# A change to a kernel

A Trainium2 kernel in Tile for eight cores. Each change is traced through the code before it is run; then its result is given, and at the end why.

## The inputs

From the reference program:

~~~python
D_MODEL = 1024
BATCH = 1
SEQ = 1024
DEPTH = 2
MIX_WIDTH = D_MODEL
POOL_WIDTH = D_MODEL // 4
SG_WIDTH = D_MODEL // 4
SB_WIDTH = D_MODEL // 2
POOL_WINDOWS = (2, 4, 8, 16)
N_POOL_GROUPS = len(POOL_WINDOWS)
POOL_GW = POOL_WIDTH // N_POOL_GROUPS
CHUNK = 128
SG_HEADS = 4
SG_HD = SG_WIDTH // SG_HEADS
SB_HD = 64
SB_HEADS = SB_WIDTH // SB_HD
Q_BLOCK = 128
IN_COLS = POOL_WIDTH + 2 * SG_WIDTH + 3 * SB_WIDTH
D_FF = 4 * D_MODEL
EPS = 1e-6
kernel_name = "hybrid_pool_sgmlp_stickbreak_block"
_drawn_inputs = setup_float32
def setup_float32(seed: int = 0) -> dict:
    key = jax.random.key(0)
    ks = jax.random.split(key, 16)
    f32 = jnp.float32
    nrm = lambda k, shape, s: jax.random.normal(k, shape, f32) * s
    return {
        "x": jax.random.normal(ks[0], (BATCH, SEQ, D_MODEL), f32),
        "norm1": 1.0 + nrm(ks[1], (DEPTH, D_MODEL), 0.02),
        "w_in": nrm(ks[2], (DEPTH, D_MODEL, IN_COLS), D_MODEL ** -0.5),
        "pool_w": nrm(ks[3], (DEPTH, N_POOL_GROUPS, POOL_GW, POOL_GW), POOL_GW ** -0.5),
        "pool_scale": 1.0 + nrm(ks[4], (DEPTH, POOL_WIDTH), 0.02),
        "sg_norm": 1.0 + nrm(ks[5], (DEPTH, SG_WIDTH), 0.02),
        "sg_w": nrm(ks[6], (DEPTH, SG_HEADS, CHUNK, CHUNK), 0.5 * CHUNK ** -0.5),
        "sg_b": 1.0 + nrm(ks[7], (DEPTH, SG_HEADS, CHUNK), 0.1),
        "w_out": nrm(ks[8], (DEPTH, MIX_WIDTH, D_MODEL), MIX_WIDTH ** -0.5),
        "norm2": 1.0 + nrm(ks[9], (DEPTH, D_MODEL), 0.02),
        "w_up": nrm(ks[10], (DEPTH, D_MODEL, D_FF), D_MODEL ** -0.5),
        "w_down": nrm(ks[11], (DEPTH, D_FF, D_MODEL), 0.5 * D_FF ** -0.5),
        "final_norm": 1.0 + nrm(ks[12], (D_MODEL,), 0.02),
    }
def setup_float32(seed=0):
    import zlib
    import numpy as np
    out = dict(_drawn_inputs(seed))
    spreads = {}
    factors = {'norm1': 3.154, 'pool_scale': 6.15, 'sg_norm': 8.0, 'norm2': 4.087, 'final_norm': 2.892}
    for name, (base, spread) in spreads.items():
        noise = np.random.default_rng([zlib.crc32(name.encode()), seed]).standard_normal(out[name].shape)
        drawn = base * np.exp(spread * noise) if base else spread * noise
        out[name] = __import__('jax').numpy.asarray(drawn.astype(out[name].dtype))
    for name, factor in factors.items():
        out[name] = (out[name] * factor).astype(out[name].dtype)
    return out
def setup_inputs():
    return {k: jnp.asarray(v).astype(jnp.bfloat16) for k, v in setup_float32(0).items()}
~~~

## The kernel

This version passes the check below. Lines that stand in the diff are not repeated here, as marked.

~~~python
import numpy as np
import ml_dtypes
import concourse.bass as bass
from concourse import mybir
from concourse.masks import make_identity
from contextlib import ExitStack
A = mybir.ActivationFunctionType
O = mybir.AluOpType
BF = mybir.dt.bfloat16
F32 = mybir.dt.float32
I32 = mybir.dt.int32
G = [list(range(8))]
D = 1024
EPS = 1e-6
POOL_W = (2, 4, 8, 16)
RSQRT_MAGIC = 0x5F3759DF
def input_shard_spec():
    c = ("core_a", "core_b", "hbm")
    return {
        "w_up": (None, None, c),
        "w_down": (None, c, None),
        "sg_w": (None, None, "hbm", None),
        "sg_b": (None, None, "hbm"),
    }
def _tables():
    tab = np.zeros((8, 128, 516), np.float32)
    s = np.concatenate([np.arange(64), np.arange(-32, 0)])[:, None]
    t = np.arange(64)[None, :]
    for c in range(8):
        for h in range(2):
            for i, w in enumerate(POOL_W):
                cnt = np.minimum(t + 64 * c + 512 * h + 1, w)
                tab[c, 0:96, 256 * h + 64 * i:256 * h + 64 * i + 64] = ((t - s >= 0) & (t - s < w)) / cnt - (t == s)
        tab[c, :, 512] = c % 2
        tab[c, :, 513] = 1 - c % 2
        tab[c, :, 514] = (np.arange(128) // 64) == c % 2
    return tab.astype(ml_dtypes.bfloat16).reshape(8 * 128, 516)
def kernel(tc, ins, outs):
    nc = tc.nc
    out = outs[0]
    tab_d = nc.inline_tensor(_tables(), name="tab")
    pid = nc.sync.partition_id()
    vpid = nc.vector.partition_id()
    with ExitStack() as st:
        cst = st.enter_context(tc.sbuf_pool(name="cst", bufs=1))
        wp = st.enter_context(tc.sbuf_pool(name="wp", bufs=1))
# ... lines 47 to 57 stand in the diff
        r0 = 0
        for nm, n in (("norm1", 16), ("norm2", 16), ("pool_scale", 4)):
# ... lines 60 to 92 stand in the diff
        nc.gpsimd.memset(dmask[:], 0.0)
        nc.gpsimd.affine_select(out=dmask[:], in_=dmask[:], compare_op=O.is_ge, fill=-30000.0,
                                base=-1, pattern=[[-1, 128]], channel_multiplier=1)
        zeros = cst.tile([128, 1], BF, name="zeros")
# ... lines 97 to 102 stand in the diff
        p = ps("t", BF)
        for k in range(8):
            nc.tensor.transpose(p[:, 128 * k:128 * k + 128], x0[:, 128 * k:128 * k + 128], ident[:])
        for h in range(2):
            nc.vector.tensor_copy(xT[h][:], p[:].rearrange("p (k t) -> p k t", k=8)[:, :, 64 * h:64 * h + 64])
        p = ps("s", BF)
        nc.tensor.transpose(p[:, 0:44], vecs[:], ident[0:44, 0:44])
        vT = cst.tile([128, 44], F32, name="vT")
        nc.vector.tensor_copy(vT[:], p[:, 0:44])
        g1 = [vT[:, 8 * l:8 * l + 8] for l in range(2)]
        g2 = [vT[:, 16 + 8 * l:24 + 8 * l] for l in range(2)]
        psc = [vT[:, 32 + 2 * l:34 + 2 * l] for l in range(2)]
        gf = vT[:, 36:44]
        par = cst.tile([128, 4], F32, name="par")
        nc.vector.tensor_copy(par[:], tab[:, 512:516])
        gsg, pw, sgb, sgT = [], [], [], []
        def small_params(l):
            t = cst.tile([64, 256], BF, name=f"gsg{l}")
            nc.scalar.dma_start(out=t[:], in_=ins["sg_norm"][l:l + 1, :].broadcast_to([64, 256]))
            gsg.append(t)
            t = cst.tile([128, 2, 128], BF, name=f"pw{l}")
            nc.vector.memset(t[:], 0.0)
            for e in range(2):
                nc.scalar.dma_start(out=t[64 * e:64 * e + 64, :, 64 * e:64 * e + 64],
                                    in_=ins["pool_w"][l].rearrange("(j e) c d -> e c j d", e=2)[e])
            pw.append(t)
            t = cst.tile([128, 2, 64], BF, name=f"sgb{l}")
            for e in range(2):
                nc.scalar.dma_start(out=t[64 * e:64 * e + 64, :, :],
                                    in_=ins["sg_b"][l].rearrange("(j e) t -> e j t", e=2)[e].unsqueeze(0).broadcast_to([64, 2, 64]))
            sgb.append(t)
            raw = cst.tile([64, 4, 128], BF, name=f"sgw{l}", tag="sgw")
            nc.scalar.dma_start(out=raw[:], in_=ins["sg_w"][l].rearrange("h t s -> t h s"))
            cat = cst.tile([64, 4, 128], BF, name=f"sgc{l}", tag="sgc")
            tmp = cst.tile([64, 4, 64], BF, name=f"sgx{l}", tag="sgx")
            nc.vector.tensor_scalar(out=tmp[:], in0=raw[:, :, 0:64], scalar1=par[0:64, 1:2], scalar2=None, op0=O.mult)
            nc.vector.scalar_tensor_tensor(out=cat[:, :, 0:64], in0=raw[:, :, 64:128], scalar=par[0:64, 0:1], in1=tmp[:],
                                           op0=O.mult, op1=O.add)
            nc.vector.tensor_scalar(out=cat[:, :, 64:128], in0=raw[:, :, 0:64], scalar1=par[0:64, 0:1], scalar2=None, op0=O.mult)
            nc.gpsimd.affine_select(out=cat[:, :, 0:64], in_=cat[:, :, 0:64], compare_op=O.is_ge, fill=0.0, base=0,
                                    pattern=[[0, 4], [-1, 64]], channel_multiplier=1)
            p = ps("s", BF)
            for h in range(4):
                nc.tensor.transpose(p[:, 64 * h:64 * h + 64], cat[:, h, :], ident[0:64, 0:64])
            t = cst.tile([128, 4, 64], BF, name=f"sgT{l}")
# ... lines 148 to 295 stand in the diff
                a = st_[i]
# ... lines 297 to 420 stand in the diff
~~~

## The check

Each version is built for the chip and then run in the instruction-level simulator with its race detector on. The run must end, and the outputs must be finite and agree with the reference within bounds. A version can fail by a data race, a semaphore race, a deadlock, NaN or inf, wrong values, a read of memory that it has not written, or a refusal by the build. The simulator fills memory that was never written with NaN and refuses most reads of bytes that still belong to an earlier tile. Tile gives a tile its slot at its first write; tiles of one tag take their slots in the order in which the code first writes them, while other ready work may be reordered; a deadlock over slots is found when the kernel is built.

## Change 1, to the kernel above

~~~diff
--- before.py
+++ after.py
@@ -47,11 +47,11 @@
         sb = st.enter_context(tc.sbuf_pool(name="sb", bufs=2))
         at = st.enter_context(tc.sbuf_pool(name="at", bufs=3))
         pp = st.enter_context(tc.psum_pool(name="pp", bufs=1))
-        banks = {"f": 3, "z": 2, "t": 1, "s": 2}
+        banks = {"f": 2, "z": 2, "t": 1, "s": 3}
         def ps(tag, dtype=F32):
             n = 512 if dtype == F32 else 1024
             return pp.tile([128, n], dtype, tag=tag, name="ps_" + tag, bufs=banks[tag])
-        x0 = cst.tile([128, D], BF, name="x0")
+        x0 = sb.tile([128, D], BF, name="x0", tag="fo", bufs=1)
         for h in range(2):
             nc.sync.dma_start(out=x0[64 * h:64 * h + 64, :], in_=ins["x"][0][bass.ds(pid * 64 + 512 * h, 64), :])
         vecs = cst.tile([44, 128], BF, name="vecs")
@@ -60,33 +60,32 @@
             nc.scalar.dma_start(out=vecs[r0:r0 + n, :], in_=ins[nm][:, :].flatten().rearrange("(k p) -> k p", p=128))
             r0 += n
         nc.scalar.dma_start(out=vecs[36:44, :], in_=ins["final_norm"][:].rearrange("(k p) -> k p", p=128))
-        def load_w1(l):
-            w = {}
-            src = ins["w_in"][l].rearrange("(k p) c -> p k c", p=128)
-            for nm, parts in (("q", ((768, 512),)), ("k", ((1280, 512),)), ("v", ((1792, 512),)),
-                              ("va", ((512, 256), (0, 256))), ("u", ((256, 256),))):
-                t = wp.tile([128, 8, sum(n for _, n in parts)], BF, name="w" + nm)
-                o = 0
-                for c0, n in parts:
-                    for k0 in range(0, 8, 4):
-                        nc.sync.dma_start(out=t[:, k0:k0 + 4, o:o + n], in_=src[:, k0:k0 + 4, c0:c0 + n])
-                    o += n
-                w[nm] = t
-            return w
-        def load_w2(l):
-            w = {}
-            for nm, src, kk in (("o", "w_out", 8), ("up", "w_up", 8), ("dn", "w_down", 4)):
-                s = ins[src][l].rearrange("(k p) c -> p k c", p=128)
-                t = wp.tile([128, kk, s.shape[2]], BF, name="w" + nm)
-                step = kk // 4 if nm == "o" else kk // 2
+        SYNC = mybir.DependencyInfo(mybir.DependencyClass.Sync, mybir.DependencyReason.DATA)
+        W = [{}, {}]
+        PARTS = {"q": ("w_in", ((768, 512),), 2), "k": ("w_in", ((1280, 512),), 2), "v": ("w_in", ((1792, 512),), 2),
+                 "va": ("w_in", ((512, 256), (0, 256)), 4), "u": ("w_in", ((256, 256),), 4),
+                 "o": ("w_out", ((0, 1024),), 1), "up": ("w_up", ((0, 512),), 2), "dn": ("w_down", ((0, 1024),), 1)}
+        def load(l, nm, dep=None):
+            src, parts, step = PARTS[nm]
+            s = ins[src][l].rearrange("(k p) c -> p k c", p=128)
+            kk = s.shape[1]
+            t = W[l][nm] = wp.tile([128, kk, sum(n for _, n in parts)], BF, name="w" + nm)
+            o = 0
+            for c0, n in parts:
                 for k0 in range(0, kk, step):
-                    nc.sync.dma_start(out=t[:, k0:k0 + step, :], in_=s[:, k0:k0 + step, :])
-                w[nm] = t
-            return w
-        W = [load_w1(0)]
+                    d = nc.sync.dma_start(out=t[:, k0:k0 + step, o:o + n], in_=s[:, k0:k0 + step, c0:c0 + n])
+                    if last[0] is not None:
+                        tc.add_manual_dep(d.ins, last[0].ins.name, SYNC)
+                    yield
+                o += n
+        def loads(l, names):
+            for nm in names:
+                yield from load(l, nm)
+        last = [None]
+        for _ in loads(0, ("q", "k", "v")):
+            pass
         tab = cst.tile([128, 516], BF, name="tab_s")
         nc.scalar.dma_start(out=tab[:], in_=tab_d[bass.ds(nc.scalar.partition_id() * 128, 128), :])
-        W[0].update(load_w2(0))
         ident = cst.tile([128, 128], BF, name="ident")
         make_identity(nc, ident[:])
         dmask = cst.tile([128, 128], BF, name="dmask")
@@ -97,6 +96,15 @@
         nc.gpsimd.memset(zeros[:], 0.0)
         onesD = cst.tile([128, 128], BF, name="onesD")
         nc.vector.memset(onesD[:], 1.0 / D)
+        eps = []
+        for i, v in enumerate((EPS, EPS - float(ml_dtypes.bfloat16(EPS)))):
+            t = cst.tile([1, 128], BF, name=f"eps{i}")
+            nc.vector.memset(t[:], v)
+            eps.append(t)
+        one = cst.tile([1, 64], BF, name="one")
+        nc.vector.memset(one[:], 1.0)
+        onef = cst.tile([1, 1], F32, name="onef")
+        nc.vector.memset(onef[:], 1.0)
         mhalf = cst.tile([128, 1], F32, name="mhalf")
         nc.vector.memset(mhalf[:], -0.5)
         xT = [cst.tile([128, 8, 64], F32, name=f"xT{h}") for h in range(2)]
@@ -148,148 +156,189 @@
             nc.vector.tensor_copy(t[:].rearrange("p a b -> p (a b)"), p[:, 0:256])
             sgT.append(t)
         S = {}
+        CHAIN, SIDE, FILL = 0, 1, 2
+        def mm(*args, **kw):
+            last[0] = nc.tensor.matmul(*args, **kw)
         def bc(ap, n):
             return ap.unsqueeze(2).broadcast_to([128, 8, n])
-        def norm(H, g, nm, dtype=BF):
+        def pre(H, g, nm):
+            xg = sb.tile([128, 8, 64], BF, name="xg" + nm)
+            nc.vector.tensor_tensor(out=xg[:], in0=xT[H][:], in1=bc(g, 64), op=O.mult)
             sq = sb.tile([128, 8, 64], BF, name="sq")
             nc.scalar.activation(out=sq[:], in_=xT[H][:], func=A.Square)
+            return xg, sq
+        def stats(sq, nm):
             p = ps("s")
             for k in range(8):
-                nc.tensor.matmul(p[:, 0:64], lhsT=onesD[:], rhs=sq[:, k, :], start=(k == 0), stop=(k == 7))
-            xg = sb.tile([128, 8, 64], F32, name="xg")
-            nc.vector.tensor_tensor(out=xg[:], in0=xT[H][:], in1=bc(g, 64), op=O.mult)
-            ms = sb.tile([128, 64], F32, name="ms")
-            nc.vector.tensor_scalar(out=ms[:], in0=p[:, 0:64], scalar1=EPS, scalar2=None, op0=O.add)
-            yi = sb.tile([128, 64], I32, name="yi")
-            nc.vector.tensor_scalar(out=yi[:], in0=ms[:].bitcast(I32), scalar1=1, scalar2=None, op0=O.logical_shift_right)
+                mm(p[:, 0:64], lhsT=onesD[:], rhs=sq[:, k, :], start=(k == 0), stop=False)
+            for i in range(2):
+                mm(p[:, 0:64], lhsT=eps[i][:], rhs=one[:], start=False, stop=(i == 1))
             y = sb.tile([128, 64], F32, name="y")
-            nc.vector.tensor_scalar(out=y[:].bitcast(I32), in0=yi[:], scalar1=-1.0, scalar2=float(RSQRT_MAGIC), op0=O.mult, op1=O.add)
-            for it in range(3):
+            nc.vector.tensor_scalar(out=y[:].bitcast(I32), in0=p[:, 0:64].bitcast(I32), scalar1=-0.5, scalar2=float(RSQRT_MAGIC),
+                                    op0=O.mult, op1=O.add)
+            for it in range(2):
                 a = sb.tile([128, 64], F32, name="nwa")
                 nc.vector.tensor_tensor(out=a[:], in0=y[:], in1=y[:], op=O.mult)
-                nc.vector.scalar_tensor_tensor(out=a[:], in0=a[:], scalar=-0.5, in1=ms[:], op0=O.mult, op1=O.mult)
-                y2 = sb.tile([128, 64], F32, name="nwy")
+                nc.vector.scalar_tensor_tensor(out=a[:], in0=a[:], scalar=-0.5, in1=p[:, 0:64], op0=O.mult, op1=O.mult)
+                y2 = sb.tile([128, 64], F32, name="nwy" + (nm if it else ""))
                 nc.vector.scalar_tensor_tensor(out=y2[:], in0=a[:], scalar=1.5, in1=y[:], op0=O.add, op1=O.mult)
                 y = y2
-            hT = sb.tile([128, 8, 64], dtype, name="hT" + nm, tag="hT1" if nm == "f" else "hT" + nm)
-            nc.vector.tensor_tensor(out=hT[:], in0=xg[:], in1=y[:].unsqueeze(1).broadcast_to([128, 8, 64]), op=O.mult)
-            return hT
+            return y
+        def column(r, nm):
+            p = ps("s")
+            mm(p[0:64, 0:1], lhsT=r[0:1, :], rhs=onef[:], start=True, stop=True)
+            c = sb.tile([64, 1], F32, name="col" + nm)
+            nc.vector.tensor_copy(c[:], p[0:64, 0:1])
+            return c
         def L1(l, H):
             w = W[l]
-            hT = norm(H, g1[l], "1")
+            hT, sq = pre(H, g1[l], "1")
+            yield 0, 0.7, CHAIN
+            r = stats(sq, "1")
             src = sb.tile([64, 3, 8, 64], BF, name="src")
-            p1, p2 = ps("s"), ps("s")
-            for c, nm in enumerate("qkv"):
-                p = (p1, p1, p2)[c]
+            p1 = ps("s")
+            for c, nm in enumerate("qk"):
                 for j in range(4):
-                    o = p[:, 256 * (c % 2) + 64 * j:256 * (c % 2) + 64 * j + 64]
                     for k in range(8):
-                        nc.tensor.matmul(o, lhsT=w[nm][:, k, 128 * j:128 * j + 128], rhs=hT[:, k, :], start=(k == 0), stop=(k == 7))
-                if c == 0:
-                    continue
+                        mm(p1[:, 256 * c + 64 * j:256 * c + 64 * j + 64], lhsT=w[nm][:, k, 128 * j:128 * j + 128], rhs=hT[:, k, :],
+                           start=(k == 0), stop=(k == 7))
+            p2 = ps("s")
+            for j in range(4):
+                for k in range(8):
+                    mm(p2[:, 64 * j:64 * j + 64], lhsT=w["v"][:, k, 128 * j:128 * j + 128], rhs=hT[:, k, :],
+                       start=(k == 0), stop=(k == 7))
+            for p, c0, n in ((p1, 0, 2), (p2, 2, 1)):
                 for e in range(2):
-                    cc = slice(0, 2) if c == 1 else slice(2, 3)
-                    n = 2 if c == 1 else 1
-                    dst = src[:, cc].rearrange("p c (j e) t -> p c j e t", e=2)[:, :, :, e, :]
-                    s = p[64 * e:64 * e + 64, 0:256 * n].rearrange("p (c j t) -> p c j t", c=n, j=4)
-                    (nc.scalar.copy if e else nc.vector.tensor_copy)(dst, s)
-            qkv = sb.tile([64, 3, 8, 64], BF, name=f"qkv{H}", bufs=1)
+                    dst = src[:, c0:c0 + n].rearrange("p c (j e) t -> p (c j) e t", e=2)[:, :, e, :]
+                    nc.vector.tensor_tensor(out=dst, in0=p[64 * e:64 * e + 64, 0:256 * n].rearrange("p (a t) -> p a t", t=64),
+                                            in1=r[64 * e:64 * e + 64, :].unsqueeze(1).broadcast_to([64, 4 * n, 64]), op=O.mult)
+            qkv = sb.tile([64, 3, 8, 64], BF, name=f"qkv{H}", bufs=2 - H)
             with tc.collective(replica_groups=G, shared_outs=[qkv[:]], sems=1, stream=f"s{H}") as cc:
                 n = cc.remote_dma_broadcast_einops(qkv[:], src[:], remote_sem=cc.sems[0], rearrange="R p c S f -> S p c R f")
                 cc.wait_inc(cc.sems[0], n, acquire=[qkv[:]])
+            S["qkv", l, H] = qkv
+            streams.append(Stream(gate(l, H, hT, r), SIDE, now[0]))
+            yield 3.5, 4.5, CHAIN
+        def gelu(t, shape, nm):
+            C3 = 0.044715
+            a = sb.tile(shape, F32, name="ga" + nm, bufs=1)
+            nc.scalar.activation(out=a[:], in_=t[:], func=A.Square)
+            nc.vector.scalar_tensor_tensor(out=a[:], in0=a[:], scalar=1.0 / C3, in1=t[:], op0=O.add, op1=O.mult)
+            nc.scalar.activation(out=a[:], in_=a[:], func=A.Sigmoid, scale=2 * (2 / np.pi) ** 0.5 * C3)
+            z = sb.tile(shape, F32, name="gz" + nm)
+            nc.vector.tensor_tensor(out=z[:], in0=a[:], in1=t[:], op=O.mult)
+            return z
+        def gate(l, H, hT, r):
+            w = W[l]
+            while "u" not in w:
+                yield 0, 0.5, SIDE
+            rc = column(r, "1")
             p = ps("s")
             for k in range(8):
-                nc.tensor.matmul(p[0:64, :], lhsT=hT[:, k, :], rhs=w["va"][:, k, :], start=(k == 0), stop=(k == 7))
-            zv = sb.tile([64, 256], F32, name="zv")
-            nc.scalar.activation(out=zv[:], in_=p[0:64, 0:256], func=A.Gelu_apprx_tanh)
+                mm(p[0:64, :], lhsT=hT[:, k, :], rhs=w["va"][:, k, :], start=(k == 0), stop=(k == 7))
+            zn = sb.tile([64, 256], F32, name="zn", bufs=1)
+            nc.scalar.mul(zn[:], p[0:64, 0:256], rc[:])
             acat = sb.tile([96, 256], BF, name="acat")
             vs = sb.tile([96, 256], BF, name="vs")
-            nc.vector.tensor_copy(acat[0:64, :], p[0:64, 256:512])
-            nc.vector.tensor_copy(vs[64:96, :], p[32:64, 256:512])
-            p = ps("s")
+            nc.scalar.mul(acat[0:64, :], p[0:64, 256:512], rc[:])
+            nc.vector.tensor_copy(vs[64:96, :], acat[32:64, :])
+            pu = ps("s")
             for j in range(2):
                 for k in range(8):
-                    nc.tensor.matmul(p[:, 64 * j:64 * j + 64], lhsT=w["u"][:, k, 128 * j:128 * j + 128], rhs=hT[:, k, :],
-                                     start=(k == 0), stop=(k == 7))
-            uT = sb.tile([128, 2, 64], F32, name="uT")
-            nc.scalar.activation(out=uT[:].rearrange("p a b -> p (a b)"), in_=p[:, 0:128], func=A.Gelu_apprx_tanh)
+                    mm(pu[:, 64 * j:64 * j + 64], lhsT=w["u"][:, k, 128 * j:128 * j + 128], rhs=hT[:, k, :],
+                       start=(k == 0), stop=(k == 7))
+            un = sb.tile([128, 2, 64], F32, name="un", bufs=1)
+            nc.vector.tensor_tensor(out=un[:], in0=pu[:, 0:128].rearrange("p (j t) -> p j t", j=2),
+                                    in1=r[:].unsqueeze(1).broadcast_to([128, 2, 64]), op=O.mult)
+            zv = gelu(zn, [64, 256], "v")
+            uT = gelu(un, [128, 2, 64], "u")
+            yield 3.0, 2.0, SIDE
             ms = sb.tile([64, 1], F32, name="msg")
-            jk = sb.tile([64, 256], F32, name="jk")
+            jk = sb.tile([64, 256], BF, name="jk", bufs=1)
             nc.vector.tensor_tensor_reduce(out=jk[:], in0=zv[:], in1=zv[:], scale=1.0 / 256, scalar=EPS,
                                            op0=O.mult, op1=O.add, accum_out=ms[:])
-            r = sb.tile([64, 1], F32, name="rsg")
-            nc.gpsimd.tensor_tensor(out=r[:], in0=ms[:], in1=mhalf[0:64, :], op=O.pow)
-            nc.vector.scalar_tensor_tensor(out=vs[0:64, :], in0=zv[:], scalar=r[:], in1=gsg[l][:], op0=O.mult, op1=O.mult)
+            rg = sb.tile([64, 1], F32, name="rsg")
+            nc.gpsimd.tensor_tensor(out=rg[:], in0=ms[:], in1=mhalf[0:64, :], op=O.pow)
+            yield 0, 1.0, SIDE
+            nc.vector.scalar_tensor_tensor(out=vs[0:64, :], in0=zv[:], scalar=rg[:], in1=gsg[l][:], op0=O.mult, op1=O.mult)
             vcat = sb.tile([128, 256], BF, name="vcat")
             nc.vector.tensor_copy(vcat[0:64, :], vs[0:64, :])
-            hv = sb.tile([96, 9, 256], BF, name="hv", bufs=1)
+            hv = sb.tile([96, 9, 256], BF, name="hv")
             if H == 0:
                 nc.gpsimd.memset(hv[:, 0, :], 0.0)
             else:
-                nc.vector.tensor_copy(hv[64:96, 0, :], S["hl"][64:96, :])
+                while ("hl", l) not in S:
+                    yield 0, 0.5, SIDE
+                nc.vector.tensor_copy(hv[64:96, 0, :], S["hl", l][64:96, :])
                 nc.gpsimd.memset(hv[0:64, 0, :], 0.0)
-            with tc.collective(replica_groups=G, shared_outs=[hv[:]], sems=1, stream=f"s{H}") as cc:
+            with tc.collective(replica_groups=G, shared_outs=[hv[:]], sems=1, stream=f"g{H}") as cc:
                 n = cc.remote_dma_broadcast_einops(hv[:, 1:9, :], vs[:], remote_sem=cc.sems[0], repeat="R p f -> S p R f")
                 cc.wait_inc(cc.sems[0], n, acquire=[hv[:, 1:9, :]])
+            yield 0, 5.0, SIDE
             nc.vector.tensor_copy(vcat[64:128, :], hv[0:64, bass.ds(vpid, 1), :].rearrange("p a f -> p (a f)"))
             nc.vector.tensor_copy(acat[64:96, :], hv[64:96, bass.ds(vpid, 1), :].rearrange("p a f -> p (a f)"))
             if H == 0:
-                S["hl"] = sb.tile([96, 256], BF, name="hl", bufs=1)
-                nc.vector.tensor_copy(S["hl"][64:96, :], hv[64:96, 8, :])
+                S["hl", l] = sb.tile([96, 256], BF, name="hl", bufs=1)
+                nc.vector.tensor_copy(S["hl", l][64:96, :], hv[64:96, 8, :])
+            yield 0, 0.8, SIDE
             yT = sb.tile([128, 4, 64], BF, name="yT")
             p = ps("s")
+            for g in range(4):
+                mm(p[64 * (g % 2):64 * (g % 2) + 64, 64 * (g // 2):64 * (g // 2) + 64],
+                   lhsT=acat[:, 64 * g:64 * g + 64], rhs=tab[0:96, 256 * H + 64 * g:256 * H + 64 * g + 64],
+                   start=True, stop=True)
+            dT = sb.tile([128, 2, 64], BF, name="dT")
+            nc.vector.tensor_copy(dT[:].rearrange("p a b -> p (a b)"), p[:, 0:128])
+            p = ps("s")
             for h in range(4):
-                nc.tensor.matmul(p[64 * (h % 2):64 * (h % 2) + 64, 64 * (h // 2):64 * (h // 2) + 64],
-                                 lhsT=vcat[:, 64 * h:64 * h + 64], rhs=sgT[l][:, h, :], start=True, stop=True)
-            sv = sb.tile([128, 2, 64], F32, name="sv")
+                mm(p[64 * (h % 2):64 * (h % 2) + 64, 64 * (h // 2):64 * (h // 2) + 64],
+                   lhsT=vcat[:, 64 * h:64 * h + 64], rhs=sgT[l][:, h, :], start=True, stop=True)
+            sv = sb.tile([128, 2, 64], F32, name="sv", bufs=1)
             nc.vector.tensor_tensor(out=sv[:], in0=p[:, 0:128].rearrange("p (j t) -> p j t", j=2), in1=sgb[l][:], op=O.add)
             nc.vector.tensor_tensor(out=yT[:, 2:4, :], in0=sv[:], in1=uT[:], op=O.mult)
-            p = ps("s")
-            for g in range(4):
-                nc.tensor.matmul(p[64 * (g % 2):64 * (g % 2) + 64, 64 * (g // 2):64 * (g // 2) + 64],
-                                 lhsT=acat[:, 64 * g:64 * g + 64], rhs=tab[0:96, 256 * H + 64 * g:256 * H + 64 * g + 64],
-                                 start=True, stop=True)
-            dT = sb.tile([128, 2, 64], BF, name="dT")
-            nc.vector.tensor_copy(dT[:].rearrange("p a b -> p (a b)"), p[:, 0:128])
+            yield 0.6, 0.6, SIDE
             p = ps("s")
             for j in range(2):
-                nc.tensor.matmul(p[:, 64 * j:64 * j + 64], lhsT=pw[l][:, j, :], rhs=dT[:, j, :], start=True, stop=True)
+                mm(p[:, 64 * j:64 * j + 64], lhsT=pw[l][:, j, :], rhs=dT[:, j, :], start=True, stop=True)
             for j in range(2):
                 nc.vector.tensor_scalar(out=yT[:, j, :], in0=p[:, 64 * j:64 * j + 64], scalar1=psc[l][:, j:j + 1],
                                         scalar2=None, op0=O.mult)
-            S["qkv", H], S["yT", H] = qkv, yT
+            S["yT", l, H] = yT
+            yield 0.1, 0, SIDE
         def AT(l, H):
-            qkv = S["qkv", H]
-            p = ps("s", BF)
+            while ("vg", l, 0) not in S and H == 1:
+                yield 0, 0.5, CHAIN
+            qkv = S["qkv", l, H]
+            p = ps("t", BF)
             for b in range(4):
                 nc.tensor.transpose(p[:, 64 * b:64 * b + 64], qkv[:, 2, 2 * b:2 * b + 2, :].rearrange("p a b -> p (a b)"), ident[0:64, 0:64])
-            vg = sb.tile([128, 4, 2, 64], BF, name=f"vg{H}", bufs=1)
-            nc.vector.tensor_copy(vg[:], p[:, 0:256].rearrange("p (b t) -> p b t", b=4).unsqueeze(2).broadcast_to([128, 4, 2, 64]))
-            S["vg", H] = vg
+            vg = sb.tile([128, 4, 2, 64], BF, name=f"vg{H}", bufs=2 - H)
+            S["vg", l, H] = vg
             ys = sb.tile([128, 8, 64], BF, name="ys")
             st_ = {}
             def s1(i):
-                n = (i + 1) * 128
-                m = at.tile([128, D], F32, name="m")
+                m = at.tile([128, D + 1], F32, name="m")
                 q = qkv[:, 0, 2 * (i % 4):2 * (i % 4) + 2, :].rearrange("p a b -> p (a b)")
-                for hh in range(H + 1):
+                for hh in range(H, -1, -1):
                     w_ = 512 if hh < H else 128 * (i % 4 + 1)
                     p = ps("z")
-                    nc.tensor.matmul(p[:, 0:w_], lhsT=q, rhs=S["qkv", hh][:, 1, 0:w_ // 64, :].rearrange("p a b -> p (a b)"),
-                                     start=True, stop=(hh < H))
+                    mm(p[:, 0:w_], lhsT=q, rhs=S["qkv", l, hh][:, 1, 0:w_ // 64, :].rearrange("p a b -> p (a b)"),
+                       start=True, stop=(hh < H))
                     if hh == H:
-                        nc.tensor.matmul(p[:, w_ - 128:w_], lhsT=ident[:], rhs=dmask[:], start=False, stop=True)
+                        mm(p[:, w_ - 128:w_], lhsT=ident[:], rhs=dmask[:], start=False, stop=True)
                     nc.scalar.activation(out=m[:, 512 * hh:512 * hh + w_], in_=p[:, 0:w_], func=A.Sigmoid, scale=-0.125)
                 st_[i] = m
             def s2(i):
                 n = (i + 1) * 128
                 m = st_[i]
-                P = at.tile([128, D + 1], F32, name="P")
+                P = m
                 nc.gpsimd.memset(P[:, n:n + 1], 1.0)
                 nc.vector.tensor_tensor_scan(out=P[:, 0:n][:, ::-1], data0=m[:, 0:n][:, ::-1], data1=zeros[:].broadcast_to([128, n]),
                                              initial=1.0, op0=O.mult, op1=O.add)
-                a = at.tile([128, D], BF, name="a", bufs=2)
-                nc.gpsimd.tensor_tensor(out=a[:, 0:n], in0=P[:, 1:n + 1], in1=P[:, 0:n], op=O.subtract)
+                a = at.tile([128, D], BF, name="a")
+                c = n // 2
+                nc.gpsimd.tensor_tensor(out=a[:, 0:c], in0=P[:, 1:c + 1], in1=P[:, 0:c], op=O.subtract)
+                nc.vector.tensor_tensor(out=a[:, c:n], in0=P[:, c + 1:n + 1], in1=P[:, c:n], op=O.subtract)
                 st_[i] = a
             def s3(i):
                 n = (i + 1) * 128
@@ -297,124 +346,174 @@
                 p = ps("t", BF)
                 for kb in range(i + 1):
                     nc.tensor.transpose(p[:, 128 * kb:128 * kb + 128], a[:, 128 * kb:128 * kb + 128], ident[:])
-                aT = at.tile([128, D], BF, name="aT", bufs=2)
+                aT = at.tile([128, D], BF, name="aT")
                 nc.scalar.copy(aT[:, 0:n], p[:, 0:n])
+                st_[i] = aT
+            def s4(i):
+                aT = st_[i]
                 p = ps("s")
                 for kb in range(i + 1):
-                    nc.tensor.matmul(p[:, 0:128], lhsT=S["vg", kb // 4][:, kb % 4].rearrange("p a b -> p (a b)"),
-                                     rhs=aT[:, 128 * kb:128 * kb + 128], start=(kb == 0), stop=(kb == i))
+                    mm(p[:, 0:128], lhsT=S["vg", l, kb // 4][:, kb % 4].rearrange("p a b -> p (a b)"),
+                       rhs=aT[:, 128 * kb:128 * kb + 128], start=(kb == 0), stop=(kb == i))
                 j = i % 4
                 nc.vector.tensor_scalar(out=ys[:, 2 * j:2 * j + 2, :].rearrange("p a b -> p (a b)"), in0=p[:, 0:128],
                                         scalar1=par[:, 2:3], scalar2=None, op0=O.mult)
             blocks = [4 * H + j for j in (3, 2, 1, 0)]
-            for step in range(6):
+            for step in range(7):
+                pe = 0.2
                 if step < 4:
                     s1(blocks[step])
-                if 1 <= step < 5:
-                    s2(blocks[step - 1])
-                if 2 <= step:
+                    pe += 0.4 * (1 + H)
+                if step == 0:
+                    nc.vector.tensor_copy(vg[:], p[:, 0:256].rearrange("p (b t) -> p b t", b=4).unsqueeze(2).broadcast_to([128, 4, 2, 64]))
+                if step < 4:
+                    s2(blocks[step])
+                if 3 <= step:
+                    s4(blocks[step - 3])
+                    pe += 0.4
+                if 2 <= step < 6:
                     s3(blocks[step - 2])
-            yg = sb.tile([128, 8, 64], BF, name="yg", bufs=1)
+                    pe += 0.5
+                if step < 6:
+                    yield pe, (1.0, 2.0)[H] if step < 5 else 1.0, CHAIN
+            yg = sb.tile([128, 8, 64], BF, name="yg")
             with tc.collective(replica_groups=G, shared_outs=[yg[:]], sems=1, stream=f"s{H}") as cc:
                 n = cc.remote_dma_broadcast_einops(yg[:], ys[:], remote_sem=cc.sems[0], rearrange="R p S f -> S p R f")
                 cc.wait_inc(cc.sems[0], n, acquire=[yg[:]])
+            S["yg", l, H] = yg
+            yield 0.5, 3.5, CHAIN
+        def L2(l, H):
+            while ("yT", l, H) not in S or "o" not in W[l]:
+                yield 0, 0.3, CHAIN
+            w, yT, yg = W[l], S["yT", l, H], S["yg", l, H]
             yp = sb.tile([128, 4, 64], BF, name="yp")
             v = yg[:].rearrange("p (j e) t -> p j e t", e=2)
             nc.vector.tensor_tensor(out=yp[:], in0=v[:, :, 0, :], in1=v[:, :, 1, :], op=O.add)
-            S["yp", H] = yp
-        def L2(l, H):
-            w = W[l]
-            yT, yp = S["yT", H], S["yp", H]
             p = ps("s")
             for b in range(8):
                 for j in range(8):
                     rhs = yT[:, j, :] if j < 4 else yp[:, j - 4, :]
-                    nc.tensor.matmul(p[:, 64 * b:64 * b + 64], lhsT=w["o"][:, j, 128 * b:128 * b + 128], rhs=rhs,
-                                     start=(j == 0), stop=(j == 7))
+                    mm(p[:, 64 * b:64 * b + 64], lhsT=w["o"][:, j, 128 * b:128 * b + 128], rhs=rhs,
+                       start=(j == 0), stop=(j == 7))
             nc.vector.tensor_tensor(out=xT[H][:], in0=xT[H][:], in1=p[:].rearrange("p (b t) -> p b t", b=8), op=O.add)
-            h2 = norm(H, g2[l], "2")
+            h2, sq = pre(H, g2[l], "2")
             hg = sb.tile([128, 8, 8, 64], BF, name="hg", tag=f"hg{H}", bufs=1)
             with tc.collective(replica_groups=G, shared_outs=[hg[:]], sems=1, stream=f"s{H}") as cc:
                 n = cc.remote_dma_broadcast_einops(hg[:].rearrange("p r k t -> p r (k t)"), h2[:].rearrange("p k t -> p (k t)"),
                                                    remote_sem=cc.sems[0], repeat="R p f -> S p R f")
                 cc.wait_inc(cc.sems[0], n, acquire=[hg[:]])
-            S["hg", H] = hg
-        def FF(l, H):
-            w, hg = W[l], S["hg", H]
+            yield 2.1, 1.6, CHAIN
+            r = stats(sq, "2")
+            r2 = sb.tile([128, 64], F32, name="r2")
+            nc.vector.tensor_tensor(out=r2[:], in0=r[:], in1=r[:], op=O.mult)
+            S["r2", H] = r2
+            yield 0.3, 3.0, FILL
+            w = W[l]
+            while ("ff", l, 0) not in S and H == 1 or "dn" not in w:
+                yield 0, 0.5, FILL
             act = sb.tile([128, 4, 512], BF, name="act")
             for m in range(4):
                 p = ps("f")
                 for k in range(8):
-                    nc.tensor.matmul(p[:].rearrange("p (r t) -> p r t", r=8), lhsT=w["up"][:, k, 128 * m:128 * m + 128],
-                                     rhs=hg[:, :, k, :], start=(k == 0), stop=(k == 7))
+                    mm(p[:].rearrange("p (r t) -> p r t", r=8), lhsT=w["up"][:, k, 128 * m:128 * m + 128],
+                       rhs=hg[:, :, k, :], start=(k == 0), stop=(k == 7))
                 rl = at.tile([128, 512], BF, name="rl", bufs=2)
                 nc.scalar.activation(out=rl[:], in_=p[:], func=A.Relu)
                 nc.vector.tensor_tensor(out=act[:, m, :], in0=rl[:], in1=rl[:], op=O.mult)
-            fs = [sb.tile([128, 8, 4, 64], BF, name=f"fs{c}", tag="fs", bufs=3) for c in range(2)]
-            fr = [sb.tile([128, 8, 256], BF, name=f"fr{c}", bufs=1) for c in range(2)]
-            with tc.collective(replica_groups=G, shared_outs=[fr[0][:], fr[1][:]], sems=2, stream=f"s{H}") as cc:
-                ns = []
-                for c in range(2):
-                    for b in range(4):
-                        p = ps("f")
-                        for k in range(4):
-                            nc.tensor.matmul(p[:], lhsT=w["dn"][:, k, 512 * c + 128 * b:512 * c + 128 * b + 128], rhs=act[:, k, :],
-                                             start=(k == 0), stop=(k == 3))
-                        eng = nc.scalar.copy if b % 2 else nc.vector.tensor_copy
-                        eng(fs[c][:, :, b, :], p[:].rearrange("p (r t) -> p r t", r=8))
-                    ns.append(cc.remote_dma_broadcast_einops(fr[c][:], fs[c][:].rearrange("p s b t -> p s (b t)"),
-                                                             remote_sem=cc.sems[c], rearrange="R p S f -> S p R f"))
-                for c in range(2):
-                    cc.wait_inc(cc.sems[c], ns[c], acquire=[fr[c][:]])
-            S["fr", H] = fr
-        def L3(l, H):
-            fr = S["fr", H]
+                yield 2.1, 0 if m < 3 else 0.9, FILL
+            fr = []
+            for c in range(2):
+                f_ = sb.tile([128, 8, 4, 64], BF, name=f"fs{c}", tag="fs", bufs=3)
+                for b in range(4):
+                    p = ps("f")
+                    for k in range(4):
+                        mm(p[:], lhsT=w["dn"][:, k, 512 * c + 128 * b:512 * c + 128 * b + 128], rhs=act[:, k, :],
+                           start=(k == 0), stop=(k == 3))
+                    eng = nc.scalar.copy if b % 2 else nc.vector.tensor_copy
+                    eng(f_[:, :, b, :], p[:].rearrange("p (r t) -> p r t", r=8))
+                    if b < 3:
+                        yield 1.05, 0, FILL
+                t = sb.tile([128, 8, 256], BF, name=f"fr{c}", bufs=1)
+                with tc.collective(replica_groups=G, shared_outs=[t[:]], sems=1, stream=f"s{H}") as cc:
+                    n = cc.remote_dma_broadcast_einops(t[:], f_[:].rearrange("p s b t -> p s (b t)"),
+                                                       remote_sem=cc.sems[0], rearrange="R p S f -> S p R f")
+                    cc.wait_inc(cc.sems[0], n, acquire=[t[:]])
+                fr.append(t)
+                if c == 0:
+                    yield 1.05, 0, FILL
+            S["ff", l, H] = True
+            yield 1.05, 0, CHAIN
             for c in range(2):
                 p = ps("s")
-                for r in range(8):
-                    nc.tensor.matmul(p[:, 0:256], lhsT=ident[:], rhs=fr[c][:, r, :], start=(r == 0), stop=(r == 7))
+                for q in range(8):
+                    mm(p[:, 0:256], lhsT=ident[:], rhs=fr[c][:, q, :], start=(q == 0), stop=(q == 7))
                 x_ = xT[H][:, 4 * c:4 * c + 4, :]
-                nc.vector.tensor_tensor(out=x_, in0=x_, in1=p[:, 0:256].rearrange("p (b t) -> p b t", b=4), op=O.add)
+                d = sb.tile([128, 4, 64], F32, name="d", bufs=1)
+                nc.vector.tensor_tensor(out=d[:], in0=p[:, 0:256].rearrange("p (b t) -> p b t", b=4),
+                                        in1=r2[:].unsqueeze(1).broadcast_to([128, 4, 64]), op=O.mult)
+                nc.vector.tensor_tensor(out=x_, in0=x_, in1=d[:], op=O.add)
+                yield 1.05, (2.5, 0.8)[c], CHAIN
         def FIN(H):
-            oT = norm(H, gf, "f")
+            xg, sq = pre(H, gf, "1")
+            yield 0, 0.7, CHAIN
+            r = stats(sq, "1")
             p = ps("t", BF)
             for k in range(8):
-                nc.tensor.transpose(p[0:64, 128 * k:128 * k + 128], oT[:, k, :], ident[:])
-            fo = sb.tile([64, D], BF, name="fo", tag="xg")
-            nc.vector.tensor_copy(fo[:], p[0:64, :])
+                nc.tensor.transpose(p[0:64, 128 * k:128 * k + 128], xg[:, k, :], ident[:])
+            yield 0.8, 1.0, CHAIN
+            rc = column(r, "f")
+            fo = sb.tile([64, D], BF, name="fo", tag="fo", bufs=1)
+            nc.vector.tensor_scalar(out=fo[:, 0:512], in0=p[0:64, 0:512], scalar1=rc[:], scalar2=None, op0=O.mult)
+            nc.scalar.mul(fo[:, 512:1024], p[0:64, 512:1024], rc[:])
             cols = ((0, 512), (512, 256), (768, 256))
             fg = [sb.tile([64, 8, 512], BF, name="fg0", tag=f"hg{H}", bufs=1)]
             fg += [at.tile([64, 8, 256], BF, name=f"fg{c}", tag="m") for c in (1, 2)]
-            with tc.collective(replica_groups=G, shared_outs=[t[:] for t in fg], sems=3, stream=f"s{H}") as cc:
-                ns = [cc.remote_dma_broadcast_einops(t[:], fo[:, c0:c0 + n], remote_sem=sem, repeat="R p f -> S p R f")
-                      for t, (c0, n), sem in zip(fg, cols, cc.sems)]
-                for t, n, sem in zip(fg, ns, cc.sems):
-                    cc.wait_inc(sem, n, acquire=[t[:]])
             for t, (c0, n) in zip(fg, cols):
+                with tc.collective(replica_groups=G, shared_outs=[t[:]], sems=1, stream=f"s{H}") as cc:
+                    i = cc.remote_dma_broadcast_einops(t[:], fo[:, c0:c0 + n], remote_sem=cc.sems[0], repeat="R p f -> S p R f")
+                    cc.wait_inc(cc.sems[0], i, acquire=[t[:]])
                 nc.sync.dma_start(out=out[0][512 * H:512 * H + 512, c0:c0 + n].rearrange("(r p) f -> p r f", p=64), in_=t[:])
+            yield 0, 0, CHAIN
+        class Stream:
+            def __init__(self, gen, cls, ready):
+                self.gen, self.cls, self.ready = gen, cls, ready
+        now = [0.0]
+        streams = []
+        queue = []
+        def chain(H):
+            for l in range(2):
+                yield from L1(l, H)
+                if (l, H) == (0, 0):
+                    queue.append(loads(0, ("va", "u", "o", "up", "dn")))
+                if (l, H) == (0, 1):
+                    queue.append(loads(1, ("q", "k", "v", "va", "u", "o")))
+                yield from AT(l, H)
+                yield from L2(l, H)
+                if (l, H) == (0, 1):
+                    queue.append(loads(1, ("up", "dn")))
+            yield from FIN(H)
         small_params(0)
-        L1(0, 0)
-        L1(0, 1)
-        AT(0, 0)
-        L2(0, 0)
-        small_params(1)
-        AT(0, 1)
-        W.append(load_w1(1))
-        FF(0, 0)
-        L2(0, 1)
-        L3(0, 0)
-        L1(1, 0)
-        AT(1, 0)
-        FF(0, 1)
-        W[1].update(load_w2(1))
-        L2(1, 0)
-        L3(0, 1)
-        L1(1, 1)
-        AT(1, 1)
-        FF(1, 0)
-        L2(1, 1)
-        L3(1, 0)
-        FIN(0)
-        FF(1, 1)
-        L3(1, 1)
-        FIN(1)
+        with tc.manual_schedule(engines={mybir.EngineType.PE, mybir.EngineType.Activation, mybir.EngineType.DVE}):
+            streams += [Stream(chain(0), CHAIN, 0.0), Stream(chain(1), CHAIN, 3.0)]
+            loaded = 0.0
+            extra = [(6.0, lambda: small_params(1))]
+            while streams:
+                ready = [s for s in streams if s.ready <= now[0] + 0.05]
+                if not ready:
+                    now[0] = min(s.ready for s in streams)
+                    continue
+                s = min(ready, key=lambda s: (s.cls, s.ready))
+                try:
+                    pe, lat, s.cls = next(s.gen)
+                    now[0] += pe
+                    s.ready = now[0] + lat
+                except StopIteration:
+                    streams.remove(s)
+                if extra and now[0] >= extra[0][0]:
+                    extra.pop(0)[1]()
+                while queue and loaded <= now[0]:
+                    try:
+                        next(queue[0])
+                        loaded = max(loaded, now[0] - 2.0) + 0.9
+                    except StopIteration:
+                        queue.pop(0)
~~~

### Trace

1. The diff, hunk by hunk.
 - Pools: PSUM tags become f 2, z 2, t 1, s 3. `x0` moves to `sb` under tag "fo" with one buffer, which `fo` in FIN later reuses.
 - Weights: `load_w1` and `load_w2` become a generator `load`. It emits one DMA, then yields, over tiles `wq`, `wk`, `wv`, `wva`, `wu`, `wo`, `wup`, `wdn`.
 - Constants: `eps`, `one` and `onef` are added.
 - Norm: split into `pre`, `stats` and `column`. Epsilon is added by matmul, and there are two Newton steps.
 - L1, gate and gelu: the gate becomes its own stream, and waits on `"u"` in `W[l]`.
 - AT: the `vg` copy moves after `s1`, the scan is in place in `m`, and the subtraction is split over two engines.
 - L2 and FF are merged. FIN scales after its transpose and has one collective per piece.
 - Driver: a scheduler in virtual time emits everything under `manual_schedule`.

2. PSUM. 2+2+1+3 = 8 banks, which is all there are. Every "s" tile is written and read with no yield in between. L1 needs p1 and p2 after `stats`' bank; three serve. FIN's "t" tile lives across `yield 0.8, 1.0, CHAIN`. Another "t" writer emitted in that gap would wait on reads that come later in code order. FF(1,1) waits for `("ff", 1, 0)` and then has 4×2.1 + 8×1.05 = 16.8 units of work, so chain 1 is past AT and short of FIN when FIN(0) runs. That closes.

3. The moved `vg` copy. Does `p` at `nc.vector.tensor_copy(vg[:], p[:, 0:256]...)` still name the transposed tile? `s1` binds its own local `p`, so AT's `p` is still the "t" tile. No yield lies between the transposes and the copy, and the next "t" tile comes at step 2 in `s3`. It closes.

4. In-place scan. `m` is [128, D+1]. For i = 7, n = 1024, so the memset takes column 1024 and `s1` wrote 0:1024. For i = 0, n = 128: column 128 by memset, 0:128 by `s1`. Input and output have the same reversed pattern, with no offset. The subtraction halves 0:c and c:n tile 0:n and read columns up to n. All are written.

5. New operands. `eps[i]` [1,128] against `one` [1,64] has contraction 1 and adds to all 128 rows. `onef` and `r[0:1, :]` are both F32. `a[:]` and `p[:, 0:64]` give the Newton step one PSUM tensor input, within the limit the Trainium skill's page PSUM — Partial Sum Buffer sets for VectorE. `vs[64:96, :]` copies 32 partitions from `acat[32:64, :]`, written by the multiply just before.

6. The generator `load`. The tile is published first: `t = W[l][nm] = wp.tile(...)`. Then `d = nc.sync.dma_start(out=t[:, k0:k0 + step, o:o + n], ...)`, then `yield`. For "u", parts are `((256, 256),)` and step is 4 with kk = 8, so there are two DMAs: k 0:4, then k 4:8 on the next resumption. Between them `"u" in W[0]` is already true with half the tile unwritten.
 The consumer is `while "u" not in w: yield 0, 0.5, SIDE`, after which `w["u"][:, k, ...]` is read for k 0 to 7. Question: can the gate be resumed between the two? The driver's clock is pure Python arithmetic, so it can be run by hand.

7. The driver, first trips.
 - now 0: chain 0 runs `pre`, ready 0.7.
 - now 0.7: L1(0,0) is emitted, gate g00 is added, `yield 3.5, 4.5` gives now 4.2, chain 0 ready 8.7.
 - now 4.2: chain 1 (ready 3.0) runs `pre`, ready 4.9. g00 finds no "u" and is ready at 4.7, then 5.2.
 - now 4.9: L1(0,1) is emitted, g01 is added, now 8.4, chain 1 ready 12.9. `small_params(1)` goes out, since 8.4 ≥ 6.0.
 - now 8.4: g01 and g00 poll, both ready 8.9.
 - now 8.7: chain 0 leaves L1, appends `loads(0, ("va", "u", "o", "up", "dn"))`, and emits AT step 0 with pe = 0.2 + 0.4 = 0.6. now 9.3, chain 0 ready 10.3.

8. Loads at now 9.3. `loaded` is 0. "va" has two parts of two DMAs, four in all. va1 sets loaded = 7.3 + 0.9 = 8.2, va2 sets 9.1, va3 sets 10.0, and the loop stops. The gates poll to 9.8, then 10.3, with nothing loaded. At now 10.3 chain 0 wins by class, emits step 1, now 10.9, ready 11.9. va4 goes out, loaded = 10.9.

9. Here `loaded <= now[0]` is a floating-point tie at 10.9. Both branches are taken.
 - Tie true: u1 goes out, loaded = 11.8, and 11.8 > 10.9 stops the loop. At 10.9 the only ready streams are g00 and g01 (10.3). g00 sees "u" in `w` and emits its `pu` matmuls for k 0 to 7. u2 has not been emitted.
 - Tie false: g00 and g01 poll at 10.9, both ready 11.4. At 11.4 g00 polls first and finds no "u"; the loads loop after it emits u1, loaded = 11.8 > 11.4. g01, ready at 11.4 ahead of chain 0 (11.9), sees "u" and emits its matmuls. u2 is again missing.
 Both branches reach the read before the write.

10. Does anything later order it? Tile takes dependencies from the traced access history, so a matmul traced before u2 gets no read-after-write edge to it. u2 becomes the later writer, and its `add_manual_dep` to `last[0]` names an earlier matmul. This is the first use of `wu`, and `small_params` does not touch `wp`. Columns k 4:8 of that tile have no writer when the matmul reads them, so the read meets bytes that were never written.

11. The other loads. "o" has eight DMAs and L2 tests only its first, but L2(0,0) follows AT plus 3.5 units, near 20, likely after the last "o" DMA at 0.9 each. "dn" has four, and its first read comes at least 8.4 units after the test. L1 of layer 1 tests nothing for q, k and v, but it follows the whole of FF and lands after their slots in the queue. No earlier fault shows.

12. Weighing. The half-published `wu` is met in the first gate that passes its test, in layer 0, on every run, because emission order is fixed by arithmetic. It would show as NaN reaching `un` if it were not caught as a read, but the cause met first is the read of unwritten SBUF. Slot order across all `sb` tags was not fully traced; a build deadlock is the lesser possibility. The forecast is a read of memory that was never written.

Verdict before the run: it reads memory that it has not written, or goes out of bounds (chance of passing: 5 in 100).

### Result

The version read memory that it had not written, or went out of bounds.

~~~text
concourse.bass_interp.WorkerFailure: Worker process crashed during simulation: 1 (exit code 1), 2 (exit code 1), 3 (exit code 1), 4 (exit code 1), 5 (exit code 1), 7 (exit code 1), 8 (exit code 1)
Worker 1 raised RuntimeError: Attempt to read data for sbuf tensor wu_538 (id: 64) accessed memory that's uninitialized
(The other workers' errors are in this exception's `raised`, and on stderr.)
~~~

## Trying a fix

Step 6 found this fault and steps 7 to 9 timed it: the tile `wu` of the message, reported by worker 1 as `wu_538`, is entered in `W[0]` before its second DMA is traced, so the poll on "u" in `gate` passes while k 4:8 is unwritten.

~~~diff
--- before.py
+++ after.py
@@ -70,5 +70,5 @@
             s = ins[src][l].rearrange("(k p) c -> p k c", p=128)
             kk = s.shape[1]
-            t = W[l][nm] = wp.tile([128, kk, sum(n for _, n in parts)], BF, name="w" + nm)
+            t = wp.tile([128, kk, sum(n for _, n in parts)], BF, name="w" + nm)
             o = 0
             for c0, n in parts:
@@ -77,4 +77,6 @@
                     if last[0] is not None:
                         tc.add_manual_dep(d.ins, last[0].ins.name, SYNC)
+                    if (c0, n) == parts[-1] and k0 + step == kk:
+                        W[l][nm] = t
                     yield
                 o += n
@@ -193,4 +195,6 @@
         def L1(l, H):
             w = W[l]
+            while "v" not in w:
+                yield 0, 0.5, CHAIN
             hT, sq = pre(H, g1[l], "1")
             yield 0, 0.7, CHAIN
~~~

A weight enters `W[l]` with its last DMA, so every test on "u", "o" or "dn" implies a fully traced tile, and `L1` now tests "v", the last of q, k, v. The second "u" DMA goes out near 13.0, and the gates follow at 15.5 and 20.6, between attention steps. The moved gates could upset slot order in "a" or "s"; walked by hand, each blocked write still finds its reader ahead. A fault hidden in later code remains the larger risk. Chance of passing: 66 in 100.

The patched version passed the check.

The run confirms the publishing hunk: the read of unwritten bytes is gone. The patched version was not run on a chip. This is a cure; it gives up only the gates' early emission. The new test in `L1` was not tested alone, and by the trace's clock it does not wait. The forecast's walk over slot order is not printed; the pass shows only that the build found no deadlock.

## Why change 1 failed

The rule that decides the case is Tile's own: a read waits only for writes traced before it, so a second DMA emitted later cannot be waited for. `tc.add_manual_dep(d.ins, last[0].ins.name, SYNC)` even orders that DMA behind an earlier matmul. Before the change, `load_w1` traced each DMA before it returned its dictionary. A chip would be harmed: the matmul consumes bytes that no DMA has written (not run).

The trace in hindsight. Steps 6 and 9 decide the case and hold: on both branches of the tie at 10.9 the gate's matmuls precede the second "u" DMA.

Step 11 is wrong on "near 20". Chain 0 leaves L1 at 8.7; AT adds 6.0 of work, 6.0 of latency and a last 0.5 plus 3.5, so L2(0,0) starts no earlier than 24.7. The last "o" DMA, at 20.5 or 21.0, still goes out before it.

Step 2's "chain 1 is past AT" was not shown by its 16.8 units, which bound only when chain 1 reaches FIN. Step 12 left the slot order of the `sb` tags untraced; the failing version was built and simulated, and the patched version passed, so no deadlock over slots stood in either.

To carry over. When a load is split into DMAs emitted by a resumable generator, check that each piece a consumer reads is emitted before the read. Publishing the polled name with the last DMA makes this certain; where the name is published earlier, run the emission clock by hand between the first and last pieces.
